# A change to a kernel

A Trainium2 kernel in Tile for eight cores. Each change is traced through the code before it is run; then its result is given, and at the end why.

## The inputs

From the reference program:

~~~python
D_MODEL = 1024
BATCH = 1
SEQ = 1024
DEPTH = 1
DN_HEAD_DIM = 128
DN_WIDTH = D_MODEL // 2
DN_HEADS = DN_WIDTH // DN_HEAD_DIM
SHORT_CONV = 4
GLA_VAL_DIM = 128
GLA_WIDTH = D_MODEL - DN_WIDTH
GLA_HEADS = GLA_WIDTH // GLA_VAL_DIM
GLA_KEY_DIM = GLA_VAL_DIM // 2
GLA_GATE_RANK = 16
GLA_TAU = 16.0
MIX_WIDTH = DN_WIDTH + GLA_WIDTH
IN_SPLITS = (DN_WIDTH, DN_WIDTH, DN_WIDTH, DN_WIDTH, DN_HEADS, DN_HEADS,
             GLA_HEADS * GLA_KEY_DIM, GLA_HEADS * GLA_KEY_DIM, GLA_WIDTH, GLA_WIDTH, GLA_GATE_RANK)
IN_WIDTH = sum(IN_SPLITS)
CHUNK = 64
D_FF = 2816
FFN_CONV = 3
ALPHA = (2.0 * DEPTH) ** 0.25
BETA_INIT = (8.0 * DEPTH) ** -0.25
EPS = 1e-6
kernel_name = "hybrid_deltanet_gla_convffn_deepnorm_adaln"
_first_inputs = setup_float32
_narrow_inputs = setup_float32
~~~

The reference program's inputs, by name, type and shape, before any split over the cores:

~~~text
x: bfloat16 [1, 1024, 1024]
c: bfloat16 [1, 1024]
ln0_g: bfloat16 [1024]
ln0_b: bfloat16 [1024]
w_ada: bfloat16 [1, 1024, 6144]
b_ada: bfloat16 [1, 6144]
w_in: bfloat16 [1, 1024, 3608]
dn_conv: bfloat16 [1, 4, 1536]
dn_a_log: bfloat16 [1, 4]
dn_dt_bias: bfloat16 [1, 4]
dn_norm_g: bfloat16 [1, 128]
gla_w_gate2: bfloat16 [1, 16, 256]
gla_b_gate: bfloat16 [1, 256]
gla_norm_g: bfloat16 [1, 128]
w_o: bfloat16 [1, 1024, 1024]
ln1_g: bfloat16 [1, 1024]
ln1_b: bfloat16 [1, 1024]
ffn_w_up: bfloat16 [1, 1024, 5632]
ffn_conv: bfloat16 [1, 3, 5632]
ffn_conv_b: bfloat16 [1, 5632]
ffn_w_down: bfloat16 [1, 2816, 1024]
ln2_g: bfloat16 [1, 1024]
ln2_b: bfloat16 [1, 1024]
~~~

## The kernel

This version passes the check below. Parts that the changes do not touch are left out, as marked.

~~~python
import numpy as np
import ml_dtypes
import concourse.bass as bass
from concourse import mybir
from concourse.libnrt import PhysicalAddress, get_dma_mask_from_physical, logical_to_physical_core_id
BF = mybir.dt.bfloat16
F32 = mybir.dt.float32
AF = mybir.ActivationFunctionType
ALU = mybir.AluOpType
AX = mybir.AxisListType
GROUPS = [list(range(8))]
ALPHA = 2.0 ** 0.25
EPS = 1e-6
NFF = 22
def input_shard_spec():
    r8 = ("core_a", "core_b", "hbm")
    hd = ("core_b", "hbm")
    return {
        "c": (None, r8),
        "w_ada": (None, r8, None),
        "dn_a_log": (None, hd),
        "gla_w_gate2": (None, None, hd),
        "gla_b_gate": (None, hd),
    }
LIMIT = 206 * 1024
LIFE = {
    "cf": (0, 1), "sumB": (4, 4), "xxx": (0, 0), "st": (0, 0), "mv": (0, 0), "hst": (0, 0), "lnv": (0, 0), "rs": (0, 0), "th": (0, 0), "sumA": (0, 0), "t8": (0, 0), "hTh": (0, 1), "rhs2": (0, 2), "brow": (0, 1), "yd": (0, 1), "spd": (0, 1), "junk2": (4, 4), "tb": (4, 5), "sso": (4, 4), "ft": (4, 4), "ftl": (4, 4), "st2": (7, 7), "y2": (7, 7),  "id0": (0, 9), "dum": (0, 0), "acs": (0, 0), "cb": (0, 7), "wupA": (0, 6), "wupB": (1, 6), "wdn": (5, 7), "wo": (4, 5),
    "r0T": (0, 5), "zg": (3, 4), "g2b": (0, 9), "b2b": (0, 9), "gtb": (0, 9),
    "wada": (0, 3), "xs": (0, 0), "xh": (0, 0), "xn": (0, 0), "xnh": (0, 0), "xr": (0, 4), "hT": (0, 4),
    "v1": (0, 0), "v2": (0, 0), "v3": (0, 4), "wqkv": (0, 1), "wgqk": (0, 3), "wzvg": (0, 4), "wgt": (0, 0),
    "ng": (0, 4), "diag": (0, 3), "gT": (0, 1), "ya": (0, 0), "sp": (0, 1), "laU": (0, 1), "dec": (0, 1),
    "dinc": (0, 4), "dstr": (0, 2), "E1": (0, 1), "E2": (0, 3), "E3": (0, 3), "E4": (0, 3), "pre": (0, 3),
    "KT": (1, 4), "QT": (1, 4), "K": (1, 3), "Q": (1, 4), "V": (1, 3), "vg": (0, 4), "sz": (0, 1),
    "qdm": (0, 4), "qd": (0, 4), "qg": (0, 4), "kdm": (0, 4), "gkT": (0, 3), "gkd": (0, 3), "gat": (0, 4),
    "Sx": (1, 4), "gS": (1, 3), "gSb": (1, 4), "sq": (1, 2), "sqT": (1, 2), "szv": (3, 4), "ez": (3, 3), "orow": (3, 4), "dfT": (3, 4), "gSin": (2, 4), "rxg": (2, 4), "kd": (1, 3), "vk": (1, 3), "deG": (1, 4),
    "N": (2, 2), "att": (2, 4), "SP": (3, 4), "rx": (3, 4), "Sin": (2, 4), "junk": (4, 4), "oz": (4, 4),
    "send": (4, 4), "recv": (2, 5), "oT": (4, 5), "dgt": (0, 0),
    "vv": (5, 5), "ony": (5, 5), "mean": (5, 5), "msq": (5, 5), "var": (5, 5), "rstd": (5, 5), "xc": (5, 5), "xt": (5, 6),
    "h1": (5, 6), "x1T": (5, 7), "act": (6, 7), "x1": (7, 7), "y2": (7, 7), "fin": (7, 8), "allo": (6, 8),
    "X4": (2, 3), "u": (3, 4), "nw": (3, 4), "AT": (3, 3), "QeT": (3, 4), "QPT": (3, 4),
}
def _consts():
    i = np.arange(128)
    r, c = i[:, None], i[None, :]
# ... lines 45 to 51 left out
    ident = np.eye(128, dtype=np.float32)
    def bd(k):
        return ((r // k) == (c // k)).astype(np.float32)
    masks = [ident, up, (r < c).astype(np.float32), bd(8)]
    for k in (8, 16, 32, 64):
        masks.append(-(bd(2 * k) - bd(k)) * up)
    b16 = np.concatenate(masks, axis=1).astype(ml_dtypes.bfloat16)
    fl = np.zeros((8, 128, 2), np.float32)
    for p in range(8):
        fl[p, :, 0] = 1.0 if p >= 4 else 0.0
        fl[p, :, 1] = 1.0 if p > 0 else 0.0
    return f32, b16, fl
def _route(arm, src, dst):
    base = arm.logical - arm.logical % 8
    a, b = (logical_to_physical_core_id(base + r, arm.pa.node_id) for r in (src, dst))
    p = PhysicalAddress.from_phys(b)
    return p.pnc, arm.pa.rid, get_dma_mask_from_physical(a, b)
def kernel(tc, ins, outs):
# ... lines 70 to 80 left out
    with tc.sbuf_pool(name="pers", bufs=1) as P, tc.psum_pool(name="ps", bufs=4) as PP:
        placed = []
        def ps(dt=F32, tag="mm"):
            return PP.tile([128, 2048 // (4 if dt == F32 else 2)], dt, name=tag, tag=tag)
        def pf(dt=F32):
            return ps(dt, "fl")
        def sb(name, shape, dt=BF, life=None):
            b, d = life or LIFE.get(name, (0, 9))
            n = 1
            for v_ in shape[1:]:
                n *= v_
            n = -(-n * (4 if dt == F32 else 2) // 64) * 64
            off = 0
            for o_, sz_, b_, d_ in sorted(placed):
                if b <= d_ and b_ <= d and off + n > o_ and o_ + sz_ > off:
                    off = o_ + sz_
            assert off + n <= LIMIT, (name, off, n, sorted(placed))
            placed.append((off, n, b, d))
            return P.tile(shape, dt, name=name, offset=off)
        cf = sb("cf", [128, 768], F32)
        cb = sb("cb", [128, 8, 128])
        ident = sb("id0", [128, 128])[:]
        flag = sb("flag", [128, 2], F32)
        U, LG, ONE = cf[:, 0:128], cf[:, 128:256], cf[:, 256:384]
        UMU = cf[:, 384:640]
        LG16 = cf[:, 640:768]
        m_inc, m_str, m_bd8 = cb[:, 1, :], cb[:, 2, :], cb[:, 3, :]
        halfm = sb("halfm", [128, 8], F32)
        halfp = sb("halfp", [128, 4], F32)
        epst = sb("epst", [128, 1], F32)
# ... lines 111 to 113 left out
        wo = sb("wo", [128, 8, 1024])
        r0T = sb("r0T", [128, 8, 160])
        zg = sb("zg", [128, 4, 2, 128])
# ... lines 117 to 120 left out
        modB = sb("modB", [128, 32], F32)
        def after(inst, others):
            inst = getattr(inst, "ins", inst)
            for o_ in others:
                tc.add_manual_dep(inst, getattr(o_, "ins", o_).name, mybir.DependencyInfo(mybir.DependencyClass.NoSync, mybir.DependencyReason.DATA), reason="table order")
        def table(name, others):
            after(nc.scalar.preload_act_table_set(name), others)
        exps, silus = [], []
# ... lines 129 to 134 left out
        v1 = sb("v1", [64, 128])
        v1b = sb("v1b", [108, 128], life=(0, 0))
        v2 = sb("v2", [88, 128])
        v3 = sb("v3", [44, 128])
# ... lines 139 to 145 left out
        alog = sb("alog", [128, 1])
        ng = sb("ng", [128, 2, 128])
        q1, q2 = nc.sync, nc.scalar
        def rows(name):
            return ins[name].rearrange("o (j p) -> (o j) p", p=128) if len(ins[name].shape) == 2 else ins[name].rearrange("(j p) -> j p", p=128)
        nc.gpsimd.memset(halfm[:], -0.5)
        nc.gpsimd.memset(halfp[:], 0.5)
        nc.gpsimd.memset(epst[:], EPS)
        onm = sb("onm", [128, 128])
        nc.gpsimd.memset(onm[:], 1.0)
        dum = sb("dum", [128, 512])
        nc.vector.memset(dum[:], 0.0)
        nc.gpsimd.dma_start(out=v1[0:48, :], in_=rows("b_ada"))
        nc.gpsimd.dma_start(out=v1[48:56, :], in_=rows("ln0_g"))
        nc.gpsimd.dma_start(out=v1[56:64, :], in_=rows("ln0_b"))
        nc.gpsimd.dma_start(out=v1b[0:8, :], in_=rows("ln1_g"))
        nc.gpsimd.dma_start(out=v1b[8:16, :], in_=rows("ln1_b"))
# ... lines 163 to 176 left out
        q2.dma_start(out=ident, in_=id_d[:, :])
        def warm(n, src=None):
            pt = pf()
            for _ in range(n):
                nc.tensor.matmul(pt[:], dum[:, 0:128], dum[:] if src is None else src, start=True, stop=True)
# ... lines 182 to 186 left out
        with tc.manual_schedule(engines={mybir.EngineType.PE, mybir.EngineType.DVE, mybir.EngineType.Activation}):
# ... lines 188 to 200 left out
            lnv = sb("lnv", [128, 4], F32)
            def act_stats(src, n, mean, ssq, sm):
                nc.scalar.activation(acs[0:n, :], src, AF.Identity, accum_out=sm)
                nc.scalar.activation(mean, sm, AF.Copy, scale=-1.0 / 1024)
                nc.scalar.activation(acs[0:n, :], src, AF.Square, bias=mean, accum_out=ssq)
# ... lines 206 to 209 left out
            def ada(j0, j1, name, gate, gate2=None):
# ... lines 211 to 219 left out
                with tc.collective(replica_groups=GROUPS, shared_outs=[every[:]], sems=1) as cc:
                    cc.remote_dma_broadcast_einops(every[:], mine[:], remote_sem=cc.sems[0], repeat="R p f -> S p R f")
                    if gate is not None:
                        nc.gpsimd.tensor_copy(gate, mine[:, 0:1])
                    cc.wait_inc(cc.sems[0], 16, acquire=[every[:]])
                return every
            for c in range(2):
# ... lines 227 to 270 left out
            def trn(c):
                for k in range(8):
                    nc.tensor.transpose(ptk[k // 2][:, (k % 2) * 512 + c * 128:(k % 2) * 512 + (c + 1) * 128], xn[:, c, k * 128:(k + 1) * 128], ident)
# ... lines 274 to 301 left out
            hTh = sb("hTh", [128, 8, 4])
            def bc8(ap, n):
                return ap.unsqueeze(2).to_broadcast((128, 8, n))
            for k in range(8):
# ... lines 306 to 309 left out
            xhT = sb("xhT", [128, 8, 5], F32)
# ... lines 311 to 313 left out
            nc.vector.tensor_tensor(hTh[:, :, 0:3], th[:], bc8(B1[:], 3), op=ALU.add)
        def f4(t):
            return t.rearrange("p c f -> p (c f)")
        def bc4(m, n=128):
            return m.unsqueeze(1).to_broadcast((m.shape[0], 4, n))
# ... lines 319 to 337 left out
        def proj(i):
            pt = pf()
            for k in range(8):
                nc.tensor.matmul(pt[:], wqkv[:, i, k, :], hT[:, k, :], start=k == 0, stop=k == 7)
            if i:
                nc.vector.tensor_copy(pre[:, i, 4:516], pt[:])
            else:
                nc.scalar.copy(pre[:, i, 4:516], pt[:])
        vg = sb("vg", [128, 4, 128])
        sz = sb("szv", [128, 4, 256])
        def gv(c):
            pt = pf()
            for k in range(8):
                nc.tensor.matmul(pt[:, 0:128], hT[:, k, c * 128:(c + 1) * 128], wzvg[:, k, 256:384], start=k == 0, stop=k == 7)
            nc.vector.tensor_copy(vg[:, c, :], pt[:, 0:128])
        def zg_(c):
            pt = pf()
            for k in range(8):
                nc.tensor.matmul(pt[:, 0:256], hT[:, k, c * 128:(c + 1) * 128], wzvg[:, k, 0:256], start=k == 0, stop=k == 7)
            silus.append(nc.scalar.activation(sz[:, c, :], pt[:, 0:256], AF.Silu))
        KT = sb("KT", [128, 512])
        QT = sb("QT", [128, 512])
        K = sb("K", [128, 4, 128])
        Q = sb("Q", [128, 4, 128])
        V = sb("V", [128, 4, 128])
        def convT(i, dT):
            pt = pf()
            for j in range(4):
                nc.tensor.matmul(pt[:], diag[:, 3 * j + i, :], pre[:, i, 1 + j:513 + j], start=j == 0, stop=j == 3)
            silus.append(nc.scalar.activation(dT[:], pt[:], AF.Silu))
        def convR(i, dR):
            pt = pf()
            for c in range(4):
                for j in range(4):
                    nc.tensor.matmul(pt[:, c * 128:(c + 1) * 128], pre[:, i, 1 + j + 128 * c:129 + j + 128 * c], diag[:, 3 * j + i, :], start=j == 0, stop=j == 3)
            silus.append(nc.scalar.activation(f4(dR[:]), pt[:], AF.Silu))
        def rowsT(src, dR, E):
            pt = pf(BF)
            for c in range(4):
                nc.tensor.transpose(pt[:, c * 128:(c + 1) * 128], src[:, c * 128:(c + 1) * 128], ident)
            E(f4(dR[:]), pt[:, 0:512])
# ... lines 379 to 385 left out
        with tc.manual_schedule(engines={mybir.EngineType.PE}):
# ... lines 387 to 471 left out
            N = sb("N", [128, 4, 128])
# ... lines 473 to 480 left out
        def nt(name):
            return sb(name, [128, 4, 128], life=LIFE.get(name, (2, 2)))
        ib = bc4(ident)
        ib2 = ident.unsqueeze(1).to_broadcast((128, 2, 128))
        T = {n: nt(n) for n in ("Nd", "NdT", "INdT", "N2", "A2", "N2T", "A4", "WT", "X0", "XT0", "Z0", "X1", "XT1", "X4")}
# ... lines 486 to 495 left out
        rqs = sb("rqs", [128, 4], F32)
        rk, rq = rn[:, 0, :], rn[:, 1, :]
# ... lines 498 to 502 left out
        nc.gpsimd.tensor_tensor(ri[:], ssn[:, 0, :], rk, op=ALU.mult)
        def mm(g, lhs, rhs, eye=False):
            pt = ps()
            for i in range(2):
                c = 2 * g + i
                o_ = pt[:, i * 128:(i + 1) * 128]
                if eye:
                    nc.tensor.matmul(o_, ident, ident, start=True, stop=False)
                nc.tensor.matmul(o_, lhs[:, c, :], rhs[:, c, :], start=not eye, stop=True)
            return pt[:, 0:256].rearrange("p (c f) -> p c f", f=128)
        def inv(g):
            sl = slice(2 * g, 2 * g + 2)
            A, D = nc.scalar.copy, nc.vector.tensor_copy
            E, F = (A, D) if g == 0 else (D, A)
# ... lines 517 to 552 left out
        qd = sb("qd", [64, 4, 128])
        qg = sb("qg", [64, 4, 128])
# ... lines 555 to 559 left out
        Sx = sb("Sx", [128, 256])
        nc.gpsimd.memset(Sx[:], 0.0)
        gS = sb("gS", [64, 4, 128], F32)
        gSb = sb("gSb", [64, 4, 128])
        def filler():
# ... lines 565 to 574 left out
            for cc_ in range(4):
                nc.tensor.transpose(pt[:, cc_ * 64:(cc_ + 1) * 64], gkT[:, cc_ * 128:(cc_ + 1) * 128], ident[0:64, 0:64])
            nc.vector.tensor_tensor(f4(gkd[:]), pt[:, 0:256], f4(E4[:]), op=ALU.mult)
            yield
        def run(gens):
            while gens:
                for g in list(gens):
                    try:
                        next(g)
                    except StopIteration:
                        gens.remove(g)
        run([inv(0), inv(1)])
        rowsT(KT, K, nc.scalar.copy)
        proj(2)
        convR(2, V)
# ... lines 590 to 592 left out
        for k in range(1, 4):
            q1.dma_start(out=wupA[:, k, :], in_=wup_d[:, k, :])
        nc.gpsimd.tensor_tensor(br[:], beta[:], rk, op=ALU.mult)
        nc.gpsimd.tensor_tensor(rkl[:], rk, eG[:, 4:8], op=ALU.mult)
        nc.gpsimd.tensor_scalar(nbr[:], br[:], -1.0, None, op0=ALU.mult)
        nc.gpsimd.tensor_scalar(rqs[:], rq, 128.0 ** -0.5, None, op0=ALU.mult)
        for c in range(4):
            nc.gpsimd.tensor_scalar(vk[:, c, 128:256], K[:, c, :], eG[:, c:c + 1], None, op0=ALU.mult)
            nc.gpsimd.tensor_scalar(vk[:, c, 0:128], V[:, c, :], ri[:, c:c + 1], None, op0=ALU.mult)
            nc.gpsimd.tensor_scalar(kd[:, c, :], K[:, c, :], rkl[:, c:c + 1], None, op0=ALU.mult)
        for k in range(4):
            q1.dma_start(out=wupB[:, k, :], in_=wup_d[:, 4 + k, :])
        X = T["X4"]
        u = nt("u")
        nw = nt("nw")
        AT = nt("AT")
        QeT = nt("QeT")
        pu = []
        for c in range(4):
            pt = ps()
            nc.tensor.matmul(pt[:, 0:256], X[:, c, :], vk[:, c, :], start=True, stop=True)
            nc.scalar.activation(nw[:, c, :], pt[:, 128:256], AF.Identity, scale=nbr[:, c:c + 1])
            nc.vector.tensor_scalar(u[:, c, :], pt[:, 0:128], br[:, c:c + 1], None, op0=ALU.mult)
            nc.gpsimd.tensor_scalar(deG[:, c, :], ident, eG[:, c:c + 1], None, op0=ALU.mult)
        for c in range(4):
            pt = ps()
            nc.tensor.matmul(pt[:, 0:128], nw[:, c, :], kd[:, c, :], start=True, stop=True)
            nc.vector.scalar_tensor_tensor(AT[:, c, :], ident, eG[:, 8 + c:9 + c], pt[:, 0:128], op0=ALU.mult, op1=ALU.add)
        SP = sb("SP", [128, 3, 256])
# ... lines 622 to 637 left out
        g0a, b0a = sb("g0a", [128, 8], F32), sb("b0a", [128, 8], F32)
# ... lines 639 to 642 left out
        for c in range(4):
            if c:
                nc.gpsimd.tensor_tensor(Pg[:, c:c + 1], Pg[:, c - 1:c], E3[:, c - 1, 127:128], op=ALU.mult)
            else:
                nc.gpsimd.memset(Pg[:, 0:1], 1.0)
        pgs = pf()
        for c in range(4):
            nc.tensor.matmul(pgs[0:64, c * 128:(c + 1) * 128], gkd[:, c, :], vg[:, c, :], start=True, stop=True)
        nc.scalar.copy(gS[:, 0, :], pgs[0:64, 0:128])
        nc.scalar.copy(gSb[:, 0, :], pgs[0:64, 0:128])
        for c in range(1, 4):
            nc.vector.scalar_tensor_tensor(gS[:, c, :] if c < 3 else Sx[0:64, 128:256], gS[:, c - 1, :], E3[:, c, 127:128], pgs[0:64, c * 128:(c + 1) * 128], op0=ALU.mult, op1=ALU.add)
            if c < 3:
                nc.scalar.copy(gSb[:, c, :], gS[:, c, :])
        Sin = sb("Sin", [128, 256])
        nc.gpsimd.memset(Sin[:], 0.0)
        with tc.collective(replica_groups=GROUPS, shared_outs=[Sin[:]], sems=1, alternate_barrier_sems=True) as cc:
            for arm in tc.SwitchCoreId([mybir.EngineType.Pool], n=512):
                me = arm.logical % 8
                if me < 4:
                    pnc, rid, mask = _route(arm, me, me + 4)
                    cc.remote_dma(Sin[:], Sx[:], remote_sem=cc.sems[0], pid=pnc, routing_id=rid, dma_engine_mask=mask)
                else:
                    cc.wait_entry_barrier(synchronizes=[Sin[:]])
                    cc.wait_inc(cc.sems[0], bin(_route(arm, me - 4, me)[2]).count("1"), acquire=[Sin[:]])
        nc.gpsimd.tensor_copy(wo[:, 0, 0:1], Sx[:, 255:256])
        q1.dma_start(out=wo[:], in_=ins["w_o"][0].rearrange("(k p) n -> p k n", p=128))
        pkq = pf()
        for c in range(4):
            cc_ = slice(c * 128, (c + 1) * 128)
            nc.tensor.matmul(pkq[:, cc_], KT[:, cc_], QT[:, cc_], start=True, stop=True)
        for c in range(4):
            nc.vector.scalar_tensor_tensor(att[:, c, :], pkq[:, c * 128:(c + 1) * 128], rk[:, c:c + 1], dinc[:, c, :], op0=ALU.mult, op1=ALU.mult)
        for c in range(4):
            pt = ps()
            nc.tensor.matmul(pt[:, 0:128], Q[:, c, :], deG[:, c, :], start=True, stop=False)
            nc.tensor.matmul(pt[:, 0:128], nw[:, c, :], att[:, c, :], start=False, stop=True)
            (nc.scalar.copy if c % 2 else nc.vector.tensor_copy)(QeT[:, c, :], pt[:, 0:128])
        QPT = nt("QPT")
        for c in range(1, 4):
            pt = ps()
            nc.tensor.matmul(pt[:, 0:128], SP[:, c - 1, 128:256], QeT[:, c, :], start=True, stop=True)
            nc.scalar.copy(QPT[:, c, :], pt[:, 0:128])
        for c in range(4):
            nc.scalar.activation(qg[:, c, :], qd[:, c, :], AF.Identity, scale=Pg[:, c:c + 1])
        for c in range(2):
            zg_(c)
            nc.gpsimd.tensor_tensor(zg[:, c].rearrange("p a f -> p (a f)"), sz[:, c, :], ng[:].rearrange("p a f -> p (a f)"), op=ALU.mult)
        pga = pf()
        p4 = pga[:].rearrange("p (c f) -> p c f", f=128)
        for c in range(4):
            nc.tensor.matmul(p4[0:64, c, :], kdm[:, c, 0:64], qdm[:, c, :], start=True, stop=True)
            nc.tensor.matmul(p4[64:128, c, 64:128], kdm[:, c, 64:128], qdm[:, c, 64:128], start=True, stop=True)
        nc.vector.tensor_tensor(gat[0:64], p4[0:64], m_inc[0:64].unsqueeze(1).to_broadcast((64, 4, 128)), op=ALU.mult)
        nc.vector.tensor_tensor(gat[64:128, :, 64:128], p4[64:128, :, 64:128], m_inc[64:128, 64:128].unsqueeze(1).to_broadcast((64, 4, 64)), op=ALU.mult)
        for c in range(2, 4):
            zg_(c)
            nc.gpsimd.tensor_tensor(zg[:, c].rearrange("p a f -> p (a f)"), sz[:, c, :], ng[:].rearrange("p a f -> p (a f)"), op=ALU.mult)
        table("natural_log_exp_and_others", silus)
        sumB = sb("sumB", [128, 32], F32)
        nc.vector.tensor_reduce(sumB[:], evB[:].rearrange("p r j -> p j r"), axis=AX.X, op=ALU.add)
        nc.vector.tensor_tensor(modB[:], sumB[:], b_adaT[:, 16:48], op=ALU.add)
        gt1, gtf1 = sb("gt1", [128, 8], F32), sb("gtf1", [128, 8], F32)
        S2, B2 = sb("S2", [128, 8], F32), sb("B2", [128, 8], F32)
        tb = sb("tb", [128, 8], F32)
        nc.vector.tensor_scalar(gt1[:], modB[:, 0:8], 1.0, None, op0=ALU.add)
        nc.vector.tensor_scalar(gtf1[:], modB[:, 24:32], 1.0, None, op0=ALU.add)
        sso = sb("sso", [128, 4, 2], F32)
        ft = sb("ft", [128, 4, 2], F32)
        ftl = sb("ftl", [128, 4, 2], F32)
        junk = sb("junk", [128, 2, 128], F32)
        bst = sb("bst", [128, 2, 6], F32, life=(4, 4))
        bmv = sb("bmv", [128, 2, 2], F32, life=(4, 4))
        oz = sb("oz", [128, 4, 256])
        dfT = sb("dfT", [128, 2, 4, 128])
        po = [pf() for _ in range(4)]
        for c in range(4):
            d, g = po[c][:, 0:128], po[c][:, 128:256]
            nc.tensor.matmul(d, att[:, c, :], u[:, c, :], start=True, stop=False)
            if c > 0:
                nc.tensor.matmul(d, QeT[:, c, :], SP[:, c - 1, 0:128], start=False, stop=False)
            nc.tensor.matmul(g, gat[:, c, :], vg[:, c, :], start=False, stop=False)
            if c > 0:
                nc.tensor.matmul(g, qd[:, c, :], gSb[:, c - 1, :], start=False, stop=False)
        for c in range(4):
            d, g = po[c][:, 0:128], po[c][:, 128:256]
            nc.tensor.matmul(d, (QPT if c else QeT)[:, c, :], Sin[:, 0:128], start=False, stop=False)
            nc.tensor.matmul(g, qg[:, c, :], Sin[0:64, 128:256], start=False, stop=True)
            nc.vector.tensor_tensor(oz[:, c, :], po[c][:, 0:256], zg[:, c].rearrange("p a f -> p (a f)"), op=ALU.mult)
            nc.scalar.activation(junk[:, 0, :], d, AF.Square, scale=rqs[:, c:c + 1], accum_out=sso[:, c, 0:1])
            if c % 2:
                nc.scalar.activation(junk[:, 1, :], g, AF.Square, accum_out=sso[:, c, 1:2])
            else:
                nc.vector.bn_stats(bst[:, c // 2, :], g)
                nc.vector.bn_aggr(bmv[:, c // 2, :], bst[:, c // 2, :])
        nc.vector.tensor_tensor(bmv[:, :, 0], bmv[:, :, 0], bmv[:, :, 0], op=ALU.mult)
        nc.vector.tensor_tensor(bmv[:, :, 0], bmv[:, :, 0], bmv[:, :, 1], op=ALU.add)
        nc.vector.tensor_scalar(sso[:, 0:4:2, 1], bmv[:, :, 0], 128.0, None, op0=ALU.mult)
        nc.scalar.activation(f4(ftl[:]), f4(sso[:]), AF.Ln, scale=1.0 / 128, bias=epst[:])
        nc.scalar.activation(f4(ft[:]), f4(ftl[:]), AF.Exp, scale=-0.5)
        nc.vector.tensor_tensor(ft[:, :, 0], ft[:, :, 0], rqs[:], op=ALU.mult)
        for c in range(4):
            nc.vector.tensor_scalar(dfT[:, 0, c, :], ident, ft[:, c, 0:1], None, op0=ALU.mult)
        for c in range(4):
            if c < 3:
                nc.scalar.activation(dfT[:, 1, c, :], ident, AF.Identity, scale=ft[:, c, 1:2])
            else:
                nc.vector.tensor_scalar(dfT[:, 1, c, :], ident, ft[:, c, 1:2], None, op0=ALU.mult)
        pt = ps()
        for _ in range(6):
            nc.tensor.matmul(pt[:], ident, oz[:, 1:3, :].rearrange("p c f -> p (c f)"), start=True, stop=True)
        send = sb("send", [128, 4, 2, 160])
        hal = sb("hal", [128, 2, 32], life=(4, 4))
        recv = sb("recv", [128, 2, 4, 160])
        nc.gpsimd.memset(recv[:, :, :, 128:160], 0.0)
        for j in range(2):
            pt = ps()
            for c in range(4):
                nc.tensor.matmul(pt[:, c * 128:(c + 1) * 128], oz[:, c, j * 128:(j + 1) * 128], dfT[:, j, c, :], start=True, stop=True)
            src = pt[:].rearrange("p (c f) -> p c f", f=128)
            E = nc.vector.tensor_copy if j else nc.scalar.copy
            E(send[:, :, j, 0:128], src)
            E(send[:, 1:4, j, 128:130], src[:, 0:3, 126:128])
            E(hal[:, j, 0:2], src[:, 3, 126:128])
        with tc.collective(replica_groups=GROUPS, shared_outs=[recv[:]], sems=2, alternate_barrier_sems=True) as cc:
            for arm in tc.SwitchCoreId([mybir.EngineType.Pool], n=512):
                me = arm.logical % 8
                b_, hh = me // 4 * 4, me % 4
                loc = 0
                for j in range(2):
                    todo = [(b_ + c, recv[:, j, hh, 0:130 if c else 128], send[:, c, j, 0:130 if c else 128]) for c in range(4)]
                    if b_ == 0:
                        todo.append((4, recv[:, j, hh, 128:130], hal[:, j, 0:2]))
                    for dst, o_, i_ in todo:
                        pnc, rid, mask = _route(arm, me, dst)
                        cc.remote_dma(o_, i_, remote_sem=cc.sems[0], pid=pnc, routing_id=rid, dma_engine_mask=mask, local_sem=cc.sems[1])
                        loc += bin(mask).count("1")
                src_ = [b_ + r for r in range(4)] + ([0, 1, 2, 3] if me == 4 else [])
                cc.wait_inc(cc.sems[0], 2 * sum(bin(_route(arm, r, me)[2]).count("1") for r in src_), acquire=[recv[:]])
                cc.wait_inc(cc.sems[1], loc, acquire_for_writing=[send[:], hal[:]], block_collective=True)
        nc.gpsimd.tensor_copy(wupA[:, 0, 0:1], recv[:, 0, 0, 0:1])
        wgate = nc.gpsimd.tensor_copy(wdn[:, 0, 0:1], recv[:, 0, 0, 0:1])
        q1.dma_start(out=wupA[:, 0, :], in_=wup_d[:, 0, :])
        for k in range(0, NFF, 2):
            q1.dma_start(out=wdn[:, k:k + 2, :], in_=wdn_d[:, k:k + 2, :])
        pr = [pf(BF), pf(BF)]
        for k in range(8):
            nc.tensor.transpose(pr[k % 2][:, k // 2 * 128:k // 2 * 128 + 128], xr[:, k * 128:(k + 1) * 128], ident)
        for k in range(8):
            if k % 2:
                nc.vector.tensor_scalar(r0T[:, k, 0:128], pr[k % 2][:, k // 2 * 128:k // 2 * 128 + 128], g0a[:, k:k + 1], b0a[:, k:k + 1], op0=ALU.mult, op1=ALU.add)
            else:
                nc.scalar.activation(r0T[:, k, 0:128], pr[k % 2][:, k // 2 * 128:k // 2 * 128 + 128], AF.Identity, scale=g0a[:, k:k + 1], bias=b0a[:, k:k + 1])
        tr = sb("tr", [128, 8, 2], F32)
        nc.vector.tensor_tensor(tr[:], xhT[:, :, 3:5], bc8(g0a[:], 2), op=ALU.mult)
        nc.vector.tensor_tensor(r0T[:, :, 128:130], tr[:], bc8(b0a[:], 2), op=ALU.add)
        pcv = ps(BF)
        nc.tensor.transpose(pcv[:, 0:44], v3[:], ident[0:44, 0:44])
        nc.vector.tensor_copy(cv3[:], pcv[:, 0:44])
        nc.vector.tensor_scalar(tb[:], modB[:, 16:24], 1.0, None, op0=ALU.add)
        nc.vector.tensor_tensor(S2[:], g1, tb[:], op=ALU.mult)
        nc.vector.tensor_tensor(tb[:], b1, tb[:], op=ALU.mult)
        nc.vector.tensor_tensor(B2[:], tb[:], modB[:, 8:16], op=ALU.add)
        S2h, B2h = sb("S2h", [128, 8], F32), sb("B2h", [128, 8], F32)
        nc.vector.tensor_scalar(S2h[:], S2[:], flag[:, 1:2], None, op0=ALU.mult)
        nc.vector.tensor_scalar(B2h[:], B2[:], flag[:, 1:2], None, op0=ALU.mult)
        g1a, b1a = sb("g1a", [128, 8], F32), sb("b1a", [128, 8], F32)
        nc.vector.tensor_scalar(g1a[:], g1, ALPHA, None, op0=ALU.mult)
        nc.vector.tensor_scalar(b1a[:], b1, ALPHA, None, op0=ALU.mult)
        pt = pf()
        for _ in range(5):
            nc.tensor.matmul(pt[:], ident, send[:, :, 1, 0:128], start=True, stop=True)
        gtb = sb("gtb", [128, 1024], life=(4, 7))
        dgt = sb("dgt", [128, 8, 128], life=(4, 6))
        for k in range(8):
            dg_ = nc.gpsimd.tensor_scalar(dgt[:, k, :], ident, gtf1[:, k:k + 1], None, op0=ALU.mult)
            after(dg_, [wgate])
        vv = sb("vv", [128, 8, 2, 160])
        ony = sb("ony", [128, 128])
        nc.gpsimd.memset(ony[:], 1.0 / 1024)
        for D in range(8):
            pt = ps()
            for k in range(8):
                nc.tensor.matmul(pt[:, 0:130], wo[:, k, D * 128:(D + 1) * 128], recv[:, k // 4, k % 4, 0:130], start=k == 0, stop=k == 7)
            nc.vector.scalar_tensor_tensor(vv[:, D, 0, 0:130], pt[:, 0:130], gt1[:, D:D + 1], r0T[:, D, 0:130], op0=ALU.mult, op1=ALU.add)
            nc.scalar.activation(vv[:, D, 1, 0:130], vv[:, D, 0, 0:130], AF.Square)
        pst = ps()
        for D in range(8):
            nc.tensor.matmul(pst[:, 0:260].rearrange("p (a f) -> p a f", f=130), ony[:], vv[:, D, :, 0:130], start=D == 0, stop=D == 7)
        for _ in range(2):
            pt = pf()
            for _ in range(5):
                nc.tensor.matmul(pt[:], ident, vv[:, 4:8, 1, 0:128], start=True, stop=True)
        m32 = sb("m32", [128, 130], F32, life=(5, 5))
        mean = sb("mean", [128, 130])
        msq = sb("msq", [128, 130], F32)
        var = sb("var", [128, 130], F32)
        rstd = sb("rstd", [128, 130])
        nc.vector.tensor_copy(m32[:], pst[:, 0:130])
        nc.scalar.copy(mean[:], m32[:])
        nc.vector.tensor_tensor(msq[:], m32[:], m32[:], op=ALU.mult)
        nc.vector.scalar_tensor_tensor(var[:], pst[:, 130:260], EPS, msq[:], op0=ALU.add, op1=ALU.subtract)
        nc.scalar.activation(msq[:], var[:], AF.Ln)
        nc.scalar.activation(rstd[:], msq[:], AF.Exp, scale=-0.5)
        xc = sb("xc", [128, 8, 160])
        xt = sb("xt", [128, 8, 160])
        h1 = sb("h1", [128, 8, 160])
        for lo, hi, E in ((0, 3, nc.vector), (6, 8, nc.gpsimd), (3, 6, nc.vector)):
            E.tensor_tensor(xc[:, lo:hi, 0:130], vv[:, lo:hi, 0, 0:130], mean[:].unsqueeze(1).to_broadcast((128, hi - lo, 130)), op=ALU.subtract)
        for lo, hi, E in ((0, 2, nc.vector), (6, 8, nc.gpsimd), (2, 6, nc.vector)):
            E.tensor_tensor(xt[:, lo:hi, 0:130], xc[:, lo:hi, 0:130], rstd[:].unsqueeze(1).to_broadcast((128, hi - lo, 130)), op=ALU.mult)
        thh = sb("thh", [128, 8, 2], F32, life=(5, 5))
        hacts = []
        for k in range(8):
            if k in (1, 4, 6, 7):
                hacts.append(nc.scalar.activation(h1[:, k, 2:130], xt[:, k, 0:128], AF.Identity, scale=S2[:, k:k + 1], bias=B2[:, k:k + 1]))
            else:
                nc.vector.tensor_scalar(h1[:, k, 2:130], xt[:, k, 0:128], S2[:, k:k + 1], B2[:, k:k + 1], op0=ALU.mult, op1=ALU.add)
            if k == 3:
                nc.vector.tensor_tensor(thh[:], xt[:, :, 128:130], S2h[:].unsqueeze(2).to_broadcast((128, 8, 2)), op=ALU.mult)
                nc.vector.tensor_tensor(h1[:, :, 0:2], thh[:], B2h[:].unsqueeze(2).to_broadcast((128, 8, 2)), op=ALU.add)
        table("silu_and_others", hacts)
        x1T = sb("x1T", [128, 8, 128])
        for k in range(8):
            nc.gpsimd.tensor_scalar(x1T[:, k, :], xt[:, k, 0:128], g1a[:, k:k + 1], b1a[:, k:k + 1], op0=ALU.mult, op1=ALU.add)
        ring = {}
        def wk(nm):
            if nm not in ring:
                ring[nm] = [[sb("%s%d" % (nm, i_), [128, 128], life=(6, 6)) for i_ in range(4)], 0]
            lst = ring[nm]
            lst[1] += 1
            return lst[0][lst[1] % 4]
        act = sb("act", [128, NFF, 128])
        allo = sb("allo", [128, 8, 1024])
        fsil = []
        def conv(o_, j, dst):
            t0 = wk("t0")
            t1 = wk("t1")
            nc.scalar.activation(t0[:], o_[:, 2:130], AF.Identity, scale=cv3[:, j:j + 1], bias=fcb[:, j:j + 1])
            nc.vector.scalar_tensor_tensor(t1[:], o_[:, 1:129], cv2[:, 44 + j:45 + j], t0[:], op0=ALU.mult, op1=ALU.add)
            nc.vector.scalar_tensor_tensor(dst, o_[:, 0:128], cv2[:, j:j + 1], t1[:], op0=ALU.mult, op1=ALU.add)
        for i in range(NFF):
            pts = []
            for a, j in enumerate((i, NFF + i)):
                pt = pf() if a else ps()
                pts.append(pt)
                for k in range(8):
                    nc.tensor.matmul(pt[:, 0:130], (wupA if k < 4 else wupB)[:, k % 4, j * 128:(j + 1) * 128], h1[:, k, 0:130], start=k == 0, stop=k == 7)
# ... lines 891 to 905 left out
        pt = ps(BF)
# ... lines 907 to 946 left out
        with tc.collective(replica_groups=GROUPS, shared_outs=[allo[:]], sems=3) as cc:
            for arm in tc.SwitchCoreId([mybir.EngineType.Pool], n=512):
# ... lines 949 to 952 left out
                if me == 0:
                    n = sum(bin(_route(arm, r, 0)[2]).count("1") for r in range(8))
                    for i, (a, b) in enumerate(cuts):
                        cc.wait_inc(cc.sems[i], n, acquire=[allo[:, :, a:b]])
        o3 = outs[0][0].rearrange("(r p) f -> p r f", p=128)
        for i, (a, b) in enumerate(cuts):
            (nc.sync if i % 2 else nc.scalar).dma_start(out=o3[:, :, a:b], in_=allo[:, :, a:b])
~~~

## The check

Each version is built for the chip and then run in the instruction-level simulator with its race detector on. The run must end, and the outputs must be finite and agree with the reference within bounds. A version can fail by a data race, a semaphore race, a deadlock, NaN or inf, wrong values, a read of memory that it has not written, or a refusal by the build. The simulator fills memory that was never written with NaN and refuses most reads of bytes that still belong to an earlier tile. Tile gives a tile its slot at its first write; tiles of one tag take their slots in the order in which the code first writes them, while other ready work may be reordered; a deadlock over slots is found when the kernel is built.

## Change 1, to the kernel above

~~~diff
--- before.py
+++ after.py
@@ -35,7 +35,7 @@
     "Sx": (1, 4), "gS": (1, 3), "gSb": (1, 4), "sq": (1, 2), "sqT": (1, 2), "szv": (3, 4), "ez": (3, 3), "orow": (3, 4), "dfT": (3, 4), "gSin": (2, 4), "rxg": (2, 4), "kd": (1, 3), "vk": (1, 3), "deG": (1, 4),
     "N": (2, 2), "att": (2, 4), "SP": (3, 4), "rx": (3, 4), "Sin": (2, 4), "junk": (4, 4), "oz": (4, 4),
     "send": (4, 4), "recv": (2, 5), "oT": (4, 5), "dgt": (0, 0),
-    "vv": (5, 5), "ony": (5, 5), "mean": (5, 5), "msq": (5, 5), "var": (5, 5), "rstd": (5, 5), "xc": (5, 5), "xt": (5, 6),
+    "vv": (5, 5), "mean": (5, 5), "msq": (5, 5), "var": (5, 5), "rstd": (5, 5), "xc": (5, 5), "xt": (5, 6),
     "h1": (5, 6), "x1T": (5, 7), "act": (6, 7), "x1": (7, 7), "y2": (7, 7), "fin": (7, 8), "allo": (6, 8),
     "X4": (2, 3), "u": (3, 4), "nw": (3, 4), "AT": (3, 3), "QeT": (3, 4), "QPT": (3, 4),
 }
@@ -153,6 +153,8 @@
         nc.gpsimd.memset(epst[:], EPS)
         onm = sb("onm", [128, 128])
         nc.gpsimd.memset(onm[:], 1.0)
+        ony = sb("ony", [128, 128])
+        nc.gpsimd.memset(ony[:], 1.0 / 1024)
         dum = sb("dum", [128, 512])
         nc.vector.memset(dum[:], 0.0)
         nc.gpsimd.dma_start(out=v1[0:48, :], in_=rows("b_ada"))
@@ -596,6 +598,8 @@
         nc.gpsimd.tensor_tensor(rkl[:], rk, eG[:, 4:8], op=ALU.mult)
         nc.gpsimd.tensor_scalar(nbr[:], br[:], -1.0, None, op0=ALU.mult)
         nc.gpsimd.tensor_scalar(rqs[:], rq, 128.0 ** -0.5, None, op0=ALU.mult)
+        rqn = sb("rqn", [128, 4], F32)
+        nc.gpsimd.tensor_scalar(rqn[:], rq, 1.0 / 128, None, op0=ALU.mult)
         for c in range(4):
             nc.gpsimd.tensor_scalar(vk[:, c, 128:256], K[:, c, :], eG[:, c:c + 1], None, op0=ALU.mult)
             nc.gpsimd.tensor_scalar(vk[:, c, 0:128], V[:, c, :], ri[:, c:c + 1], None, op0=ALU.mult)
@@ -665,7 +669,7 @@
                 else:
                     cc.wait_entry_barrier(synchronizes=[Sin[:]])
                     cc.wait_inc(cc.sems[0], bin(_route(arm, me - 4, me)[2]).count("1"), acquire=[Sin[:]])
-        nc.gpsimd.tensor_copy(wo[:, 0, 0:1], Sx[:, 255:256])
+        wogate = nc.gpsimd.tensor_copy(wo[:, 0, 0:1], Sx[:, 255:256])
         q1.dma_start(out=wo[:], in_=ins["w_o"][0].rearrange("(k p) n -> p k n", p=128))
         pkq = pf()
         for c in range(4):
@@ -687,7 +691,9 @@
             nc.scalar.activation(qg[:, c, :], qd[:, c, :], AF.Identity, scale=Pg[:, c:c + 1])
         for c in range(2):
             zg_(c)
-            nc.gpsimd.tensor_tensor(zg[:, c].rearrange("p a f -> p (a f)"), sz[:, c, :], ng[:].rearrange("p a f -> p (a f)"), op=ALU.mult)
+            zp = nc.gpsimd.tensor_tensor(zg[:, c].rearrange("p a f -> p (a f)"), sz[:, c, :], ng[:].rearrange("p a f -> p (a f)"), op=ALU.mult)
+            if c:
+                after(zp, [wogate])
         pga = pf()
         p4 = pga[:].rearrange("p (c f) -> p c f", f=128)
         for c in range(4):
@@ -697,8 +703,9 @@
         nc.vector.tensor_tensor(gat[64:128, :, 64:128], p4[64:128, :, 64:128], m_inc[64:128, 64:128].unsqueeze(1).to_broadcast((64, 4, 64)), op=ALU.mult)
         for c in range(2, 4):
             zg_(c)
-            nc.gpsimd.tensor_tensor(zg[:, c].rearrange("p a f -> p (a f)"), sz[:, c, :], ng[:].rearrange("p a f -> p (a f)"), op=ALU.mult)
-        table("natural_log_exp_and_others", silus)
+            zp = nc.gpsimd.tensor_tensor(zg[:, c].rearrange("p a f -> p (a f)"), sz[:, c, :], ng[:].rearrange("p a f -> p (a f)"), op=ALU.mult)
+            if c:
+                after(zp, [wogate])
         sumB = sb("sumB", [128, 32], F32)
         nc.vector.tensor_reduce(sumB[:], evB[:].rearrange("p r j -> p j r"), axis=AX.X, op=ALU.add)
         nc.vector.tensor_tensor(modB[:], sumB[:], b_adaT[:, 16:48], op=ALU.add)
@@ -716,70 +723,71 @@
         oz = sb("oz", [128, 4, 256])
         dfT = sb("dfT", [128, 2, 4, 128])
         po = [pf() for _ in range(4)]
+        recv = sb("recv", [128, 2, 4, 160])
+        nc.gpsimd.memset(recv[:, :, :, 0:2], 0.0)
         for c in range(4):
             d, g = po[c][:, 0:128], po[c][:, 128:256]
             nc.tensor.matmul(d, att[:, c, :], u[:, c, :], start=True, stop=False)
             if c > 0:
                 nc.tensor.matmul(d, QeT[:, c, :], SP[:, c - 1, 0:128], start=False, stop=False)
             nc.tensor.matmul(g, gat[:, c, :], vg[:, c, :], start=False, stop=False)
-            if c > 0:
-                nc.tensor.matmul(g, qd[:, c, :], gSb[:, c - 1, :], start=False, stop=False)
+        for c in range(1, 4):
+            nc.tensor.matmul(po[c][:, 128:256], qd[:, c, :], gSb[:, c - 1, :], start=False, stop=False)
+        for c in range(4):
+            nc.tensor.matmul(po[c][:, 128:256], qg[:, c, :], Sin[0:64, 128:256], start=False, stop=False)
+        sqs = []
         for c in range(4):
             d, g = po[c][:, 0:128], po[c][:, 128:256]
-            nc.tensor.matmul(d, (QPT if c else QeT)[:, c, :], Sin[:, 0:128], start=False, stop=False)
-            nc.tensor.matmul(g, qg[:, c, :], Sin[0:64, 128:256], start=False, stop=True)
+            nc.tensor.matmul(d, (QPT if c else QeT)[:, c, :], Sin[:, 0:128], start=False, stop=True)
             nc.vector.tensor_tensor(oz[:, c, :], po[c][:, 0:256], zg[:, c].rearrange("p a f -> p (a f)"), op=ALU.mult)
-            nc.scalar.activation(junk[:, 0, :], d, AF.Square, scale=rqs[:, c:c + 1], accum_out=sso[:, c, 0:1])
+            sqs.append(nc.scalar.activation(junk[:, 0, :], d, AF.Square, scale=rqn[:, c:c + 1], accum_out=sso[:, c, 0:1]))
             if c % 2:
-                nc.scalar.activation(junk[:, 1, :], g, AF.Square, accum_out=sso[:, c, 1:2])
+                sqs.append(nc.scalar.activation(junk[:, 1, :], g, AF.Square, scale=128.0 ** -0.5, accum_out=sso[:, c, 1:2]))
             else:
                 nc.vector.bn_stats(bst[:, c // 2, :], g)
                 nc.vector.bn_aggr(bmv[:, c // 2, :], bst[:, c // 2, :])
-        nc.vector.tensor_tensor(bmv[:, :, 0], bmv[:, :, 0], bmv[:, :, 0], op=ALU.mult)
-        nc.vector.tensor_tensor(bmv[:, :, 0], bmv[:, :, 0], bmv[:, :, 1], op=ALU.add)
-        nc.vector.tensor_scalar(sso[:, 0:4:2, 1], bmv[:, :, 0], 128.0, None, op0=ALU.mult)
-        nc.scalar.activation(f4(ftl[:]), f4(sso[:]), AF.Ln, scale=1.0 / 128, bias=epst[:])
-        nc.scalar.activation(f4(ft[:]), f4(ftl[:]), AF.Exp, scale=-0.5)
-        nc.vector.tensor_tensor(ft[:, :, 0], ft[:, :, 0], rqs[:], op=ALU.mult)
-        for c in range(4):
-            nc.vector.tensor_scalar(dfT[:, 0, c, :], ident, ft[:, c, 0:1], None, op0=ALU.mult)
-        for c in range(4):
-            if c < 3:
-                nc.scalar.activation(dfT[:, 1, c, :], ident, AF.Identity, scale=ft[:, c, 1:2])
+                nc.vector.scalar_tensor_tensor(sso[:, c, 1:2], bmv[:, c // 2, 0:1], bmv[:, c // 2, 0:1], bmv[:, c // 2, 1:2], op0=ALU.mult, op1=ALU.add)
+        nc.gpsimd.tensor_scalar(f4(ftl[:]), f4(sso[:]), EPS, None, op0=ALU.add)
+        nc.gpsimd.tensor_tensor(f4(ft[:]), f4(ftl[:]), halfm[:, 0:8], op=ALU.pow)
+        nc.gpsimd.tensor_tensor(ft[:, :, 0], ft[:, :, 0], rqs[:], op=ALU.mult)
+        dacts = []
+        for j, c, E in ((0, 0, 0), (1, 0, 1), (0, 1, 0), (1, 1, 0), (1, 2, 1), (0, 2, 0), (1, 3, 1), (0, 3, 0)):
+            if E:
+                dacts.append(nc.scalar.activation(dfT[:, j, c, :], ident, AF.Identity, scale=ft[:, c, j:j + 1]))
             else:
-                nc.vector.tensor_scalar(dfT[:, 1, c, :], ident, ft[:, c, 1:2], None, op0=ALU.mult)
+                nc.vector.tensor_scalar(dfT[:, j, c, :], ident, ft[:, c, j:j + 1], None, op0=ALU.mult)
         pt = ps()
-        for _ in range(6):
-            nc.tensor.matmul(pt[:], ident, oz[:, 1:3, :].rearrange("p c f -> p (c f)"), start=True, stop=True)
-        send = sb("send", [128, 4, 2, 160])
-        hal = sb("hal", [128, 2, 32], life=(4, 4))
-        recv = sb("recv", [128, 2, 4, 160])
-        nc.gpsimd.memset(recv[:, :, :, 128:160], 0.0)
-        for j in range(2):
-            pt = ps()
-            for c in range(4):
-                nc.tensor.matmul(pt[:, c * 128:(c + 1) * 128], oz[:, c, j * 128:(j + 1) * 128], dfT[:, j, c, :], start=True, stop=True)
-            src = pt[:].rearrange("p (c f) -> p c f", f=128)
-            E = nc.vector.tensor_copy if j else nc.scalar.copy
-            E(send[:, :, j, 0:128], src)
-            E(send[:, 1:4, j, 128:130], src[:, 0:3, 126:128])
-            E(hal[:, j, 0:2], src[:, 3, 126:128])
+        for n_ in range(12):
+            nc.tensor.matmul(pt[:], ident, oz[:, 1:3, :].rearrange("p c f -> p (c f)") if n_ < 6 else oz[:, 2:4, :].rearrange("p c f -> p (c f)"), start=True, stop=True)
+        send = sb("send", [128, 2, 544])
+        sevs = {0: [], 1: []}
+        for g in range(2):
+            for j in range(2):
+                pt = ps()
+                for i in range(2):
+                    c = 2 * g + i
+                    nc.tensor.matmul(pt[:, i * 128:(i + 1) * 128], oz[:, c, j * 128:(j + 1) * 128], dfT[:, j, c, :], start=True, stop=True)
+                E = nc.vector.tensor_copy if j else nc.scalar.copy
+                sevs[j].append(E(send[:, j, 2 + 256 * g:258 + 256 * g], pt[:, 0:256]))
+        table("natural_log_exp_and_others", silus + sqs + dacts + sevs[0])
         with tc.collective(replica_groups=GROUPS, shared_outs=[recv[:]], sems=2, alternate_barrier_sems=True) as cc:
             for arm in tc.SwitchCoreId([mybir.EngineType.Pool], n=512):
                 me = arm.logical % 8
                 b_, hh = me // 4 * 4, me % 4
                 loc = 0
+                todo = []
                 for j in range(2):
-                    todo = [(b_ + c, recv[:, j, hh, 0:130 if c else 128], send[:, c, j, 0:130 if c else 128]) for c in range(4)]
+                    todo += [(c, b_ + c, recv[:, j, hh, 0 if c else 2:130], send[:, j, c * 128 + (0 if c else 2):c * 128 + 130]) for c in range(4)]
                     if b_ == 0:
-                        todo.append((4, recv[:, j, hh, 128:130], hal[:, j, 0:2]))
-                    for dst, o_, i_ in todo:
+                        todo.append((4, 4, recv[:, j, hh, 0:2], send[:, j, 512:514]))
+                if True:
+                    for _, dst, o_, i_ in sorted(todo, key=lambda t_: t_[0] // 2):
                         pnc, rid, mask = _route(arm, me, dst)
                         cc.remote_dma(o_, i_, remote_sem=cc.sems[0], pid=pnc, routing_id=rid, dma_engine_mask=mask, local_sem=cc.sems[1])
                         loc += bin(mask).count("1")
                 src_ = [b_ + r for r in range(4)] + ([0, 1, 2, 3] if me == 4 else [])
                 cc.wait_inc(cc.sems[0], 2 * sum(bin(_route(arm, r, me)[2]).count("1") for r in src_), acquire=[recv[:]])
-                cc.wait_inc(cc.sems[1], loc, acquire_for_writing=[send[:], hal[:]], block_collective=True)
+                cc.wait_inc(cc.sems[1], loc, acquire_for_writing=[send[:]], block_collective=True)
         nc.gpsimd.tensor_copy(wupA[:, 0, 0:1], recv[:, 0, 0, 0:1])
         wgate = nc.gpsimd.tensor_copy(wdn[:, 0, 0:1], recv[:, 0, 0, 0:1])
         q1.dma_start(out=wupA[:, 0, :], in_=wup_d[:, 0, :])
@@ -790,16 +798,18 @@
             nc.tensor.transpose(pr[k % 2][:, k // 2 * 128:k // 2 * 128 + 128], xr[:, k * 128:(k + 1) * 128], ident)
         for k in range(8):
             if k % 2:
-                nc.vector.tensor_scalar(r0T[:, k, 0:128], pr[k % 2][:, k // 2 * 128:k // 2 * 128 + 128], g0a[:, k:k + 1], b0a[:, k:k + 1], op0=ALU.mult, op1=ALU.add)
+                r_ = nc.vector.tensor_scalar(r0T[:, k, 2:130], pr[k % 2][:, k // 2 * 128:k // 2 * 128 + 128], g0a[:, k:k + 1], b0a[:, k:k + 1], op0=ALU.mult, op1=ALU.add)
             else:
-                nc.scalar.activation(r0T[:, k, 0:128], pr[k % 2][:, k // 2 * 128:k // 2 * 128 + 128], AF.Identity, scale=g0a[:, k:k + 1], bias=b0a[:, k:k + 1])
+                r_ = nc.scalar.activation(r0T[:, k, 2:130], pr[k % 2][:, k // 2 * 128:k // 2 * 128 + 128], AF.Identity, scale=g0a[:, k:k + 1], bias=b0a[:, k:k + 1])
+            after(r_, sevs[k % 2])
         tr = sb("tr", [128, 8, 2], F32)
-        nc.vector.tensor_tensor(tr[:], xhT[:, :, 3:5], bc8(g0a[:], 2), op=ALU.mult)
-        nc.vector.tensor_tensor(r0T[:, :, 128:130], tr[:], bc8(b0a[:], 2), op=ALU.add)
+        r_ = nc.vector.tensor_tensor(tr[:], xhT[:, :, 3:5], bc8(g0a[:], 2), op=ALU.mult)
+        after(r_, sevs[1])
+        nc.vector.tensor_tensor(r0T[:, :, 0:2], tr[:], bc8(b0a[:], 2), op=ALU.add)
         pcv = ps(BF)
         nc.tensor.transpose(pcv[:, 0:44], v3[:], ident[0:44, 0:44])
         nc.vector.tensor_copy(cv3[:], pcv[:, 0:44])
-        nc.vector.tensor_scalar(tb[:], modB[:, 16:24], 1.0, None, op0=ALU.add)
+        after(nc.vector.tensor_scalar(tb[:], modB[:, 16:24], 1.0, None, op0=ALU.add), sevs[1])
         nc.vector.tensor_tensor(S2[:], g1, tb[:], op=ALU.mult)
         nc.vector.tensor_tensor(tb[:], b1, tb[:], op=ALU.mult)
         nc.vector.tensor_tensor(B2[:], tb[:], modB[:, 8:16], op=ALU.add)
@@ -810,16 +820,14 @@
         nc.vector.tensor_scalar(g1a[:], g1, ALPHA, None, op0=ALU.mult)
         nc.vector.tensor_scalar(b1a[:], b1, ALPHA, None, op0=ALU.mult)
         pt = pf()
-        for _ in range(5):
-            nc.tensor.matmul(pt[:], ident, send[:, :, 1, 0:128], start=True, stop=True)
+        for n_ in range(9):
+            nc.tensor.matmul(pt[:], ident, (oz[:, 1:3, :].rearrange("p c f -> p (c f)") if n_ < 2 else send[:, 1, 2:514]), start=True, stop=True)
         gtb = sb("gtb", [128, 1024], life=(4, 7))
         dgt = sb("dgt", [128, 8, 128], life=(4, 6))
         for k in range(8):
             dg_ = nc.gpsimd.tensor_scalar(dgt[:, k, :], ident, gtf1[:, k:k + 1], None, op0=ALU.mult)
             after(dg_, [wgate])
         vv = sb("vv", [128, 8, 2, 160])
-        ony = sb("ony", [128, 128])
-        nc.gpsimd.memset(ony[:], 1.0 / 1024)
         for D in range(8):
             pt = ps()
             for k in range(8):
@@ -833,15 +841,13 @@
             pt = pf()
             for _ in range(5):
                 nc.tensor.matmul(pt[:], ident, vv[:, 4:8, 1, 0:128], start=True, stop=True)
-        m32 = sb("m32", [128, 130], F32, life=(5, 5))
         mean = sb("mean", [128, 130])
         msq = sb("msq", [128, 130], F32)
         var = sb("var", [128, 130], F32)
         rstd = sb("rstd", [128, 130])
-        nc.vector.tensor_copy(m32[:], pst[:, 0:130])
-        nc.scalar.copy(mean[:], m32[:])
-        nc.vector.tensor_tensor(msq[:], m32[:], m32[:], op=ALU.mult)
+        nc.scalar.activation(msq[:], pst[:, 0:130], AF.Square)
         nc.vector.scalar_tensor_tensor(var[:], pst[:, 130:260], EPS, msq[:], op0=ALU.add, op1=ALU.subtract)
+        nc.vector.tensor_copy(mean[:], pst[:, 0:130])
         nc.scalar.activation(msq[:], var[:], AF.Ln)
         nc.scalar.activation(rstd[:], msq[:], AF.Exp, scale=-0.5)
         xc = sb("xc", [128, 8, 160])
@@ -853,18 +859,19 @@
             E.tensor_tensor(xt[:, lo:hi, 0:130], xc[:, lo:hi, 0:130], rstd[:].unsqueeze(1).to_broadcast((128, hi - lo, 130)), op=ALU.mult)
         thh = sb("thh", [128, 8, 2], F32, life=(5, 5))
         hacts = []
+        nc.vector.tensor_tensor(thh[:], xt[:, :, 0:2], S2h[:].unsqueeze(2).to_broadcast((128, 8, 2)), op=ALU.mult)
+        hal_ = nc.vector.tensor_tensor(h1[:, :, 0:2], thh[:], B2h[:].unsqueeze(2).to_broadcast((128, 8, 2)), op=ALU.add)
         for k in range(8):
             if k in (1, 4, 6, 7):
-                hacts.append(nc.scalar.activation(h1[:, k, 2:130], xt[:, k, 0:128], AF.Identity, scale=S2[:, k:k + 1], bias=B2[:, k:k + 1]))
+                hacts.append(nc.scalar.activation(h1[:, k, 2:130], xt[:, k, 2:130], AF.Identity, scale=S2[:, k:k + 1], bias=B2[:, k:k + 1]))
             else:
-                nc.vector.tensor_scalar(h1[:, k, 2:130], xt[:, k, 0:128], S2[:, k:k + 1], B2[:, k:k + 1], op0=ALU.mult, op1=ALU.add)
-            if k == 3:
-                nc.vector.tensor_tensor(thh[:], xt[:, :, 128:130], S2h[:].unsqueeze(2).to_broadcast((128, 8, 2)), op=ALU.mult)
-                nc.vector.tensor_tensor(h1[:, :, 0:2], thh[:], B2h[:].unsqueeze(2).to_broadcast((128, 8, 2)), op=ALU.add)
+                hv_ = nc.vector.tensor_scalar(h1[:, k, 2:130], xt[:, k, 2:130], S2[:, k:k + 1], B2[:, k:k + 1], op0=ALU.mult, op1=ALU.add)
+                if k > 2:
+                    after(hv_, [hal_])
         table("silu_and_others", hacts)
         x1T = sb("x1T", [128, 8, 128])
         for k in range(8):
-            nc.gpsimd.tensor_scalar(x1T[:, k, :], xt[:, k, 0:128], g1a[:, k:k + 1], b1a[:, k:k + 1], op0=ALU.mult, op1=ALU.add)
+            nc.gpsimd.tensor_scalar(x1T[:, k, :], xt[:, k, 2:130], g1a[:, k:k + 1], b1a[:, k:k + 1], op0=ALU.mult, op1=ALU.add)
         ring = {}
         def wk(nm):
             if nm not in ring:
~~~

### Trace

1. Hunks in order.
 - `LIFE` loses `ony`, so `sb` gives it the default (0, 9). Its tile and memset move to the setup.
 - `rqn` [128,4] F32 is added on Pool.
 - `wogate` names the copy into `wo`. `zp` for c = 1, 2, 3 gets an order edge behind it.
 - The table preload moves from before `sumB` to after the `send` evacuations.
 - `recv` and its memset move above the `po` matmuls. The memset now covers columns 0:2 instead of 128:160.
 - The `po` accumulation (tag `fl`, four banks) is reordered and its stop flags change.
 - The norm moves from Ln/Exp to a Pool `pow`. `dfT` is split anew over two engines.
 - `send` becomes [128,2,544], `hal` goes, and the exchange slices change.
 - The `r0T` and `xt` slices put the halo at 0:2, and `h1` and `x1T` read `xt` to match.
 - The warm matmuls change. `m32` goes, and mean and square come straight from `pst`.

2. `ony` and `rqn`. `nc.gpsimd.memset(ony[:], 1.0 / 1024)` writes the whole tile before the first read, in the `pst` matmuls. `rqn` is written from `rq`, as `rqs` is on the line above. Both last (0, 9), so no other tile shares their bytes. Growth is 256 + 64 bytes; `m32` (576), `hal` and 384 bytes of `send` go. First fit shifts later offsets, and the total cannot be formed from the printed lines.

3. Can `after(zp, [wogate])` close a cycle? `wogate` reads `Sx` and needs the slot of `wo`, life (4, 5). Sharers must end by 3 or start at 6. The printed earlier readers (among them those of `K`, `V`, `vk`, `kd`, `gkd`, `X4`, `AT`, `gS`) precede `wogate` in the code and need nothing from `zg`. `zp` comes later in the code, on the same Pool queue. The edges point forward. For c = 2, 3 `if c:` is always true, which adds only more forward edges.
 `zg_` takes `fl` slots that Silu frees, not `zp`, so PSUM does not join a loop either.

4. `po` accumulation. For c = 0: `d` with `start=True` clears the bank's bits and writes 0:128. `g` with `start=False` finds clear bits in 128:256 and overwrites. Then `qg`·`Sin` adds into g, and `QeT`·`Sin` adds into d. For c = 2: d starts, adds `SP[:, 1]`, g overwrites with `gat`, adds `gSb[:, 1]`, adds `Sin`, and d adds `QPT`. For c = 3 the indices are 2 and 3. Does any later start clear the partial sums? Each c has its own bank and only one `start=True`, issued first. The Trainium skill (PSUM) says `first_mm` clears bits, over the whole bank on the quadrants that the matmul writes, and that `last_mm` has no observable effect. Hence g ending on `stop=False` changes no data. The readers of g and d follow d's last matmul in the code and touch the same tile, so Tile orders them.
 `Sin[0:64]` with `qg` of 64 partitions is a legal contraction.

5. Norm arithmetic. Before: Σ(d·rq/√128)²/128 + EPS. Now: Σ(d·rq/128)² + EPS, the same number. For odd c, g is scaled by 128^-0.5, so its sum is already divided by 128. For even c, `scalar_tensor_tensor` gives mean·mean + var, the mean square. All eight `sso` columns are written: [c,0] by ScalarE, [1,1] and [3,1] by ScalarE, [0,1] and [2,1] by VectorE. The Pool line adds EPS, and `pow` with `halfm[:, 0:8]` (memset to -0.5) gives the reciprocal root. Operands are SBUF F32 [128,8], so Pool reads no PSUM. Whether an earlier Pool `pow` exists lies in left-out lines. The `rqs` multiply is kept.

6. `dfT` pairs: (0,0), (1,0), (0,1), (1,1), (1,2), (0,2), (1,3), (0,3). All eight appear once, so the four diagonal matmul pairs read only written blocks.

7. `send`. g = 0 writes 2:258, g = 1 writes 258:514, each 256 columns from `pt[:, 0:256]`. Columns 0:2 and 514:544 stay unwritten. Reads: c = 0 takes 2:130; c = 1 takes 128:258; c = 3 takes 384:514; the halo takes 512:514; the warm matmul takes 2:514. None touches an unwritten column. Column 128 holds token 126, so c = 1 gets tokens 126 and 127 and then its own 128.

8. `recv`. `0 if c else 2:130` is the slice from 0 or 2 to 130. Lengths are 128 for c = 0 and 130 otherwise, equal on both sides. Core 4 receives 2:130 from its own group and 0:2 from cores 0 to 3, with no overlap. Core 0 has 0:2 only from the memset. Is 130:160 read? The `wo` matmuls read `0:130` and the gates read column 0, so no.
 Could a peer's write race with the memset? The memset precedes the collective that names `recv[:]` in `shared_outs`, so entry follows it. The tile's life (2, 5) already covers the earlier first write, so the slot sharers ended by 1.

9. Semaphore counts. Each source sends two DMAs, one per j, to each of its four cores; cores 0–3 also send two to core 4. For me = 4, `src_` has eight entries, times two: it matches. Other cores have four entries. `loc` sums every issued mask. The sort by `t_[0] // 2` changes only order: c = 0, 1 for both j, then 2, 3, then halo. The key is an integer, so access patterns are never compared. `acquire_for_writing=[send[:]]` drops only the deleted `hal`.

10. Table preload. Its edges are on `silus`, `sqs`, `dacts` and `sevs[0]`, where j = 0 selects `nc.scalar.copy`: all on ScalarE and all earlier in the code. Between the old place and the new one ScalarE runs Square, Identity and copies; the Ln and Exp there are gone. The next Ln reads `var`, much later. `after(r_, sevs[k % 2])` pairs odd k with VectorE and even k with ScalarE, so engines match, and `sevs` does not depend on `r0T`.

11. PSUM tags. In `mm`: warm `pt`, four `send` banks, `pcv`, then the D loop; each send bank is freed by its copy. In `fl`: four `po`, two `pr`, warm `pt`; `pr` waits for `po` readers, which need only `zg` and `Sin`. The warm matmuls are 512 columns, one bank, with written operands.

12. Token shift. `r0T` main goes to 2:130 and the halo to 0:2, together 0:130 as read. `vv` and `xt` inherit this. `h1[:, k, 2:130]` reads `xt[:, k, 2:130]`, the halo `xt[:, :, 0:2]`, and `x1T` reads 2:130. `hal_` comes after all `xt` writes; VectorE k = 3, 5 follow it. No old index remains in the printed lines, apart from `vv[:, 4:8, 1, 0:128]` in a warm matmul whose output no printed line reads.

13. Statistics. ScalarE squares `pst[:, 0:130]` into `msq`; `var` uses one PSUM input and SBUF `msq`; VectorE copies `mean`. ScalarE and VectorE both read this bank, which would collide if simultaneous, but Tile serializes two engines on one bank of a tensor. Ln rewrites `msq` after `var` has read it.

14. Weighing. No fault was found. The riskiest access is the exchange into `recv` columns 0:2; it is closed by `nc.gpsimd.memset(recv[:, :, :, 0:2], 0.0)` ahead of the barrier and by `send` being filled over exactly 2:514. What remains open is placement after the shifted offsets, where the assertion in `sb` could refuse the build, and the Pool `pow`. The forecast is a pass.

Verdict before the run: it passes the check (chance of passing: 84 in 100).

### Result

The version passed the check.

## Why change 1 passed

A near version read memory that it had not written, or went out of bounds:

~~~text
concourse.bass_interp.WorkerFailure: Worker process crashed during simulation: 3 (exit code 1), 4 (exit code 1), 6 (exit code 1), 7 (exit code 1), 8 (exit code 1)
Worker 3 raised RuntimeError: Attempt to read data for sbuf tensor send_1993 (id: 165) accessed memory that's potentially conflicting with
- wada_127 (line 99, id: 25)
(The other workers' errors are in this exception's `raised`, and on stderr.)
~~~

From that version to this one:

~~~diff
--- before.py
+++ after.py
@@ -822,5 +822,5 @@
         pt = pf()
         for n_ in range(9):
-            nc.tensor.matmul(pt[:], ident, (oz[:, 1:3, :].rearrange("p c f -> p (c f)") if n_ < 2 else send[:, 1, 0:512]), start=True, stop=True)
+            nc.tensor.matmul(pt[:], ident, (oz[:, 1:3, :].rearrange("p c f -> p (c f)") if n_ < 2 else send[:, 1, 2:514]), start=True, stop=True)
         gtb = sb("gtb", [128, 1024], life=(4, 7))
         dgt = sb("dgt", [128, 8, 128], life=(4, 6))
~~~

The change lays `send` out as 544 columns per j, but the evacuations `E(send[:, j, 2 + 256 * g:258 + 256 * g], pt[:, 0:256])` fill only 2:258 and 258:514. Columns 0:2 and 514:544 are never written, so any reader must stay inside 2:514.

All of them do. The exchange reads 2:130, 128:258, 256:386 and 384:514 for c = 0 to 3, and 512:514 for the halo. The easy place to slip is the warm matmul, whose output `pt` no printed line reads: `send[:, 1, 2:514]` takes exactly the 512 written columns.

The near version read `send[:, 1, 0:512]` instead, the sole difference. Its first two columns were written by nobody as `send`. Life (4, 4) lets `send` take bytes of `wada`, life (0, 3), so the simulator named a read of `send` in conflict with `wada`. The rule is from the check: most reads of bytes that still belong to an earlier tile are refused, here even one by a matmul whose result is discarded.

`recv` needs the same care. Chunk 0 sends only 2:130. On core 4 the halo sends of cores 0 to 3 fill columns 0:2; on core 0 only `nc.gpsimd.memset(recv[:, :, :, 0:2], 0.0)` supplies them, and the `wo` matmuls read them as part of `0:130`. Omitting that memset was not run.

On a chip. No chip run of this version is shown, and a pass in the simulator leaves that open.

The trace in hindsight. The forecast was right. Step 7 decided it: it found columns 0:2 and 514:544 of `send` unwritten and checked the readers that it listed, the warm matmul included, against 2:514. It did not list the c = 2 send, 256:386, which also lies inside. Step 11 has one false reason: "`po` readers, which need only `zg` and `Sin`". Those readers also use `rqn`, and the matmuls feeding them need `att`, `u`, `QeT`, `SP`, `gat`, `vg`, `qd`, `gSb`, `qg` and `QPT`. All are produced earlier in the code, so no loop follows. The pass settles the two doubts left open: the shifted offsets fit `LIMIT`, and Pool's `pow` is accepted by the build and simulator. Steps 2 and 5 could not settle these from the printed lines.

To carry over. When a tile's layout gains a leading pad, list the columns actually written and check every reader's slice against them, including matmuls whose result is discarded.
